# A change to a kernel

A Trainium2 kernel in raw Bass. Each change is traced through the code before it is run; then its result is given, and at the end why.

## The inputs

From the reference program:

~~~python
D_MODEL = 1024
BATCH = 1
SEQ = 512
DEPTH = 2
GRID_W = 64
CTX_LEN = 256
BRANCH_W = D_MODEL // 2
N_BRANCH = 3
M_HEADS = 4
M_DV = BRANCH_W // M_HEADS
M_DQK = M_DV // 2
M_CHUNK = 128
M_INIT = -1e30
POOL_GROUPS = 4
POOL_GC = BRANCH_W // POOL_GROUPS
POOL_WINDOWS = (2, 4, 8, 16)
NA_HEADS = 8
NA_DH = BRANCH_W // NA_HEADS
NA_KH = 8
NA_KW = 16
N_EXPERTS = 16
EXPERT_FF = D_MODEL
EC_FACTOR = 2
ROPE_BASE = 10000.0
RMS_EPS = 1e-6
N_MOD = 6
SPLIT_SIZES = (M_HEADS * M_DQK, M_HEADS * M_DQK, M_HEADS * M_DV, M_HEADS * M_DV, 4 * M_HEADS,
               POOL_GROUPS * POOL_GC, NA_HEADS * NA_DH, NA_HEADS * NA_DH, NA_HEADS * NA_DH,
               N_BRANCH * D_MODEL)
PROJ_W = sum(SPLIT_SIZES)
kernel_name = 'hybrid_mlstm_pool_natten_ecmoe_dit'
_drawn_inputs = setup_inputs
def setup_inputs(seed: int = 0) -> dict:
    key = jax.random.key(seed)
    ks = jax.random.split(key, 20)
    f32 = jnp.float32
    def nrm(k, shape, scale):
        return jax.random.normal(k, shape, f32) * scale
    D = D_MODEL
    lin = jnp.linspace(3.0, 6.0, M_HEADS, dtype=f32)
    gb_base = jnp.zeros((4, M_HEADS), f32).at[1].set(lin).at[3].set(lin)
    return {
        'x': nrm(ks[0], (BATCH, SEQ, D), 1.0),
        'c': nrm(ks[1], (BATCH, D), 1.0),
        'ctx': nrm(ks[2], (BATCH, CTX_LEN, D), 1.0),
        'c_ctx': nrm(ks[3], (D,), 1.0),
        'norm_gain': 1.0 + nrm(ks[4], (DEPTH, 4, D), 0.05),
        'ada_w': nrm(ks[5], (DEPTH, D, N_MOD * D), 0.5 * D ** -0.5),
        'ada_b': nrm(ks[6], (DEPTH, N_MOD * D), 0.02),
        'w_in': nrm(ks[7], (DEPTH, D, PROJ_W), D ** -0.5),
        'mlstm_gate_bias': gb_base[None] + nrm(ks[8], (DEPTH, 4, M_HEADS), 0.1),
        'pool_w': nrm(ks[9], (DEPTH, POOL_GROUPS, POOL_GC, POOL_GC), POOL_GC ** -0.5),
        'pool_scale': 1.0 + nrm(ks[10], (DEPTH, BRANCH_W), 0.1),
        'na_rpb': nrm(ks[11], (DEPTH, NA_HEADS, 2 * NA_KH - 1, 2 * NA_KW - 1), 0.1),
        'w_branch': nrm(ks[12], (DEPTH, N_BRANCH, BRANCH_W, D), BRANCH_W ** -0.5),
        'w_out': nrm(ks[13], (DEPTH, D, D), D ** -0.5),
        'router_w': nrm(ks[14], (DEPTH, D, N_EXPERTS), D ** -0.5),
        'w_gate': nrm(ks[15], (DEPTH, N_EXPERTS, D, EXPERT_FF), D ** -0.5),
        'w_up': nrm(ks[16], (DEPTH, N_EXPERTS, D, EXPERT_FF), D ** -0.5),
        'w_down': nrm(ks[17], (DEPTH, N_EXPERTS, EXPERT_FF, D), EXPERT_FF ** -0.5),
    }
def setup_inputs(seed=0):
    import zlib
    import numpy as np
    out = dict(_drawn_inputs(seed))
    spreads = {}
    factors = {'na_rpb': 3.789}
    for name, (base, spread) in spreads.items():
        noise = np.random.default_rng([zlib.crc32(name.encode()), seed]).standard_normal(out[name].shape)
        drawn = base * np.exp(spread * noise) if base else spread * noise
        out[name] = __import__('jax').numpy.asarray(drawn.astype(out[name].dtype))
    for name, factor in factors.items():
        out[name] = (out[name] * factor).astype(out[name].dtype)
    return out
~~~

## The kernel

This version passes the check below. Parts that the changes do not touch are left out, as marked.

~~~python
import concourse.bass as bass
from concourse import mybir
from contextlib import ExitStack
F32 = mybir.dt.float32
F32R = mybir.dt.float32r
U32 = mybir.dt.uint32
ALU = mybir.AluOpType
ACT = mybir.ActivationFunctionType
AX = mybir.AxisListType
D, S, CTX, DEPTH = 1024, 512, 256, 2
TOK = S + CTX
P = 128
KD = D // P
LT, CT = S // P, CTX // P
NT = LT + CT
BW = D // 2
KB = BW // P
MH, DV, DK = 4, 128, 64
# ... lines 19 to 23 left out
NE, FF = 16, 1024
# ... lines 25 to 64 left out
def build(nc, A, out):
    ctx = ExitStack()
    with ctx:
        def sb(name, width, dt=F32, parts=P):
            return ctx.enter_context(nc.sbuf_tensor(name, [parts, width], dt))
        made = {}
        def sem(name):
            if name not in made:
                made[name] = ctx.enter_context(nc.semaphore(name))
            return made[name]
# ... lines 75 to 78 left out
        x_raw = sb("x_sb", NT * D)[:, :]
        x_sb = x_raw.rearrange("p (t d) -> p t d", t=NT)
# ... lines 81 to 84 left out
        zone = sb("zone", ZW)
# ... lines 86 to 92 left out
        br_lo = low_r.rearrange("p (b k t) -> p b k t", b=3, k=KB)
# ... lines 94 to 100 left out
        def cut(area, off, pattern=None, width=None, parts=P, **k):
            ap = area[0:parts, off:off + width]
            return ap.rearrange(pattern, **k) if pattern else ap
# ... lines 104 to 122 left out
        at = [0]
# ... lines 124 to 137 left out
        ss, ssx, rstd = sm(NT), sm(NT), sm(NT)
# ... lines 139 to 206 left out
        grow = cut(zone, 26900, "p (s d) -> p s d", 2048, s=2)
# ... lines 208 to 213 left out
        xn = cut(zone, 12288, "p (t d) -> p t d", 6144, t=NT)
# ... lines 215 to 221 left out
        gidx = cut(zone, 25800, None, NE + 2).bitcast(U32)
        icur = cut(zone, 25820, None, 1).bitcast(U32)
        twide = cut(zone, 26100, "p (x g n) -> p x g n", 512, parts=2 * NE, x=2, g=2)
        gval = cut(zone, 25822, "p (g e) -> p g e", 2 * NE, g=2)
        sidx = cut(zone, 25854, "p (g e) -> p g e", 2 * NE, g=2).bitcast(U32)
        gcur = cut(zone, 25886, None, 2)
        iprev = cut(zone, 25888, None, 2).bitcast(U32)
# ... lines 229 to 232 left out
        gained = [cut(zone, 19456 + 1024 * i, None, 1024) for i in range(2)]
        xeT = cut(zone, 19456, "p (k c) -> p k c", 768, k=KD)
        gsil = cut(zone, 20224, None, 768)
        hidm = cut(zone, 20992, None, 768)
        hidL = cut(zone, 21760, "p (b g m) -> p b g m", 512, b=4, g=2)
        hidC = cut(zone, 22272, "p (b g m) -> p b g m", 256, b=2, g=4)
        ytm = cut(zone, 22528, None, 768)
# ... lines 240 to 245 stand in the diff
        PS = [ctx.enter_context(nc.psum_tensor(f"ps{i}", [P, 1024], F32)) for i in range(4)]
        def bank(j):
            return PS[j // 2][:, (j % 2) * 512:(j % 2) * 512 + 512]
        v_dram = [dram(f"v_dram{l}", (S, BW)) for l in range(DEPTH)]
        xn_dram = [dram(f"xn_dram{l}", (TOK, D)) for l in range(DEPTH)]
        x_dram = [dram(f"x_dram{l}", (S, D)) for l in range(DEPTH)]
        moe_dram = [dram("moe_lat", (S, D)), dram("moe_ctx", (CTX, D))]
# ... lines 253 to 256 left out
        def add(key, src, slot, pat, **k):
            filled[slot] += 1
            units[key] = (src, slot, filled[slot], pat, k)
        w_in, ada, wbr, wout = A["w_in"], A["ada_w"], A["w_branch"], A["w_out"]
        def kn512(w, c):
            return w[:, c:c + 512].rearrange("(k p) n -> p k n", p=P)
        ORDER = ((("ada", 0), 0), (("ada", 1), 1), (("ada", 2), 2), (("ada", 3), 3), (("qk", 0), 1), (("qk", 1), 2), (("v", 0), 0),
# ... lines 264 to 269 stand in the diff
        moe_base = []
        for l in range(DEPTH):
            def nxt(key, src, slot):
                add((l,) + key, src, slot, None)
# ... lines 274 to 280 stand in the diff
                    nxt(key, half_cols(*key), slot)
            for q in range(12):
                c = C_BG + 256 * q
                add((l, "bg", q), w_in[l][:, c:c + 256].rearrange("(k p) n -> p k n", p=P), 1 + q % 2, None)
# ... lines 285 to 289 left out
        SPLITS = [(name, half) for name in ("qk", "v", "o", "kn", "qn", "vn", "pu") for half in HALVES.get(name, (0, 1))] \
            + [(name, q) for q in range(12) for name in ("bg", "wb")]
        NSP = len(SPLITS)
# ... lines 293 to 307 stand in the diff
        def nt(l):
            return NT if l == 0 else LT
        def TW(l):
            return P * nt(l)
        def streams(l):
            return [(0, 0, S)] + ([(1, S, CTX)] if l == 0 else [])
        def br_hi(b):
# ... lines 315 to 319 left out
        SETS = [[(0, 0, 64, 2, 0), (1, 64, 32, 4, 512)], [(0, 0, 64, 2, 0)]]
# ... lines 321 to 331 left out
        def end_act(l, name):
            return len(END_ACT) * l + END_ACT.index(name) + 1
# ... lines 334 to 351 left out
        def _(pe):
            mm, tr = nc.tensor.matmul, nc.tensor.transpose
            def unit(key):
                src, slot, count, _, _ = units[key]
# ... lines 356 to 389 left out
            for l in range(DEPTH):
                first = l == 0
                if first:
                    pe.wait_ge(sem("stage_in"), 80 * DEPTH)
                    for j in range(DEPTH):
                        i = tr(bank(0)[:, j * P:j * P + NP_ROWS], stage[j][0:NP_ROWS, :], ident[0:NP_ROWS, 0:NP_ROWS])
                    i.then_inc(sem("stage_T"), 1)
# ... lines 397 to 419 stand in the diff
                    if k >= 4:
                        pe.wait_ge(sem("n1_dve"), n1_dve(l, "low", k - 4))
                    for t in range(NT):
                        i = tr(PS[k % 4][:, t * P:(t + 1) * P], xn[:, t, k * P:(k + 1) * P], ident)
# ... lines 424 to 461 left out
                        pe.wait_ge(sem("proj_out"), l * PER["proj_out"] + 6)
# ... lines 463 to 469 left out
                for u, name in enumerate(("qk", "v")):
                    banks = (QK_BANKS, V_BANKS)[u]
                    for half in range(2):
                        w = split_unit(l, name, half)
                        for t in range(NT):
                            if u and half == 0 and t:
                                pe.wait_ge(sem("proj_out"), l * PER["proj_out"] + t)
                            slot = 12 * u + 6 * half + t
                            if slot < 6 and slot % 2 == 0:
                                pe.wait_ge(sem("n1_dve"), n1_dve(l, "low", 4 + slot // 2))
                            if slot == 6:
                                pe.wait_ge(sem("n1_dve"), n1_dve(l, "low", KD - 1))
# ... lines 482 to 486 left out
                                i.then_inc(sem("proj"), 1)
# ... lines 488 to 503 left out
                pe.wait_ge(sem("proj_out"), (l + 1) * PER["proj_out"])
# ... lines 505 to 583 left out
                            i.then_inc(sem("oproj"), 1)
# ... lines 585 to 616 left out
                    pe.wait_ge(sem("np_out"), l * PER["np_out"] + n + 1)
# ... lines 618 to 638 left out
                def turn(n):
# ... lines 640 to 669 left out
                pe.wait_ge(sem("np_out"), l * PER["np_out"] + 2 * KB)
# ... lines 671 to 679 left out
                        pe.wait_ge(sem("np_out"), l * PER["np_out"] + 2 * KB + t - 3)
# ... lines 681 to 685 left out
                    i.then_inc(sem("np"), 1)
                released[l, "vn", 0] = ("half", l * PER["half"] + 6)
                released[l, "vn", 1] = ("np", l * PER["np"] + 2 * KB + NT)
                pe.wait_ge(sem("np_out"), (l + 1) * PER["np_out"])
# ... lines 690 to 739 left out
                        pe.wait_ge(sem("br_lo"), l * PER["br_lo"] + KB * (bi + 1))
# ... lines 741 to 833 left out
                ns = nslot[l]
# ... lines 835 to 846 left out
                def gather_T(e, add_):
                    pe.wait_ge(sem("xe_in"), l * PER["xe_in"] + 16 * e + 16 * (1 + add_))
                    pe.sem_inc(sem("turn"), 1)
                    for k in range(KD):
                        i = tr(PS[0][:, k * 128:k * 128 + ns], rows_of(k), ident[0:ns, 0:ns])
                    i.then_inc(sem("xe_T"), 1)
                gather_T(0, 0)
                pe.wait_ge(sem("early_in"), 32 * (l + 1))
                pe.wait_ge(sem("end_act"), end_act(l, "growS1"))
                def in_half(s, gi):
                    w = slot_ap(s).rearrange("p (k n) -> p k n", k=4)
                    _, c0, M, G, _ = SETS[l][gi]
# ... lines 859 to 864 left out
                def out_half(s, gi):
                    w = slot_ap(s).rearrange("p (k n) -> p k n", k=4)
                    _, _, M, G, _ = SETS[l][gi]
# ... lines 868 to 874 left out
                def place(e, t):
                    pe.wait_ge(sem("oh_add"), 4 * e + (t + 1))
                    pe.sem_inc(sem("turn"), 1)
                    for j in range(2):
# ... lines 879 to 885 stand in the diff
                            pe.wait_ge(sem("ytm"), l * PER["ytm"] + e + 1)
                            pe.sem_inc(sem("turn"), 1)
                            if not first:
                                pe.wait_ge(sem("oh"), e + 1)
                                pe.sem_inc(sem("turn"), 1)
                        for half in range(2):
# ... lines 892 to 895 left out
                            pe.sem_inc(sem("turn"), 1)
                            i = in_half(s + half, 0)
                            if not first:
                                i.then_inc(sem("unit_done"), 1)
                        if first:
                            i.then_inc(sem(("gate_L", "up_L")[s // 2]), 1)
                            for half in range(2):
                                in_half(s + half, 1).then_inc(sem("unit_done"), 1)
                    pe.wait_ge(sem("hid"), l * PER["hid"] + e + 2)
                    if not first:
                        pe.wait_ge(sem("oh_add"), 4 * e + 6)
                        pe.sem_inc(sem("turn"), 1)
# ... lines 908 to 914 stand in the diff
                        for b in range(2):
                            i = tr(bank(7)[:, b * P:(b + 1) * P], hidm[:, 512 + b * P:512 + (b + 1) * P], ident)
                        i.then_inc(sem("hid_Tc"), 1)
                    pe.wait_ge(sem("hidL"), l * PER["hidL"] + e + 1)
                    pe.sem_inc(sem("turn"), 1)
                    for s in (4, 5):
                        pe.wait_ge(w_ready(s), e * 16 + 16 * (moe_base[l][s] + 1))
                        pe.sem_inc(sem("turn"), 1)
                        i = out_half(s, 0)
                        if not first:
                            i.then_inc(sem("unit_done"), 1)
                    if first:
                        pe.wait_ge(sem("hidC"), e + 1)
# ... lines 928 to 936 stand in the diff
                        for j in range(2):
                            mm(PS[LAST_PS[t]][:, 512 * j:512 * j + 512], ident, xn[:, t, 512 * j:512 * j + 512], start=True, stop=False)
                        if t == 0:
                            pe.wait_ge(sem("ytm"), l * PER["ytm"] + NE + 1)
# ... lines 941 to 946 left out
        def _(act):
# ... lines 948 to 953 left out
            def split(l, h):
                _, slot, count, _, _ = units[(l,) + SPLITS[h]]
                act.wait_ge(w_ready(slot), 16 * count)
                A_(unit_hi(slot, ring_r), unit_lo(slot), ACT.Copy).then_inc(sem("w_hi"), 1)
# ... lines 958 to 969 left out
            for l in range(DEPTH):
# ... lines 971 to 975 left out
                def row_root(t):
                    link(A_(junk, x_sb[:, t, :], ACT.Square, accum_out=ssx[:, t:t + 1]))
                    A_(ssx[:, t:t + 1], ssx[:, t:t + 1], ACT.Sqrt, bias=epsc, scale=1.0 / D).then_inc(sem("n1_ss"), 1)
                def row_scaled(t):
                    act.wait_ge(sem("n1_dve"), n1_dve(l, "rstd", t))
                    A_(xn[:, t, :], x_sb[:, t, :], ACT.Copy, scale=rstd[:, t:t + 1]).then_inc(sem("n1_xn"), 1)
                if first:
                    act.wait_ge(sem("x_in"), 32)
                    for t in range(NT):
                        row_root(t)
                        if t in (2, 4):
                            row_scaled(t - 2)
                    row_scaled(4)
                    ada_rows(0, 0, 6)
                else:
# ... lines 991 to 997 stand in the diff
                            ada_rows(l, 0, 6)
# ... lines 999 to 1007 stand in the diff
                    A_(PS[k % 4][:, 0:S], PS[k % 4][:, 0:S], ACT.Identity, bias=cS(l, 0)[:, k, 0:1],
                       scale=cA[0][:, k, 0:1]).then_inc(sem("n1_colL"), 1)
                    act.wait_ge(sem("n1_colL"), l * KD + k + 1)
                    act.wait_ge(sem("n1_colC"), l * KD + k + 1)
                    A_(hi_r[:, k, :], PS[k % 4][:, 0:TOK], ACT.Copy).then_inc(sem("h_hi"), 1)
                split(l, 2)
                act.wait_ge(sem("narrow"), l + 1)
                A_(part, PS[3][:, 0:TOK], ACT.Copy).then_inc(sem("part"), 1)
# ... lines 1016 to 1021 left out
                for t in range(NT):
                    act.wait_ge(sem("proj"), l * PER["proj"] + t + 1)
                    if t < nt(l):
                        A_(qk_tm[:, t, 0:256], bank(QK_BANKS[t])[:, 0:256], ACT.Copy, scale=DK ** -0.5)
                    A_(qk_tm[:, t, 256:512], bank(QK_BANKS[t])[:, 256:512], ACT.Copy).then_inc(sem("proj_out"), 1)
# ... lines 1027 to 1061 left out
                    act.wait_ge(sem("proj"), l * PER["proj"] + NT + t + 1)
                    A_(v_ext[:, t, :, 0:DV], bank(V_BANKS[t]).rearrange("p (h n) -> p h n", h=MH), ACT.Copy)\
                        .then_inc(sem("proj_out"), 1)
# ... lines 1065 to 1076 left out
                for n in range(12):
                    r, c = n % 2, (FW, BWD)[n % 2][n // 2]
                    if c < nt(l):
# ... lines 1080 to 1086 left out
                        for h in range(MH):
                            x0 = 129 * (h // 2)
                            i = A_(qcs[u % 2][:, h, :], bank(2 + h % 2)[:, x0:x0 + 129], ACT.Copy,
                                   scale=xp0[:, r, 4 * (n // 2) + h:4 * (n // 2) + h + 1])
# ... lines 1091 to 1109 left out
                    act.wait_ge(sem("oproj"), l * PER["oproj"] + t + 1)
# ... lines 1111 to 1125 left out
                    act.wait_ge(sem("np"), l * PER["np"] + g + 1)
                    A_(knT[:, f, :], PS[f][:, 0:TOK], ACT.Copy).then_inc(sem("np_out"), 1)
# ... lines 1128 to 1132 left out
                    act.wait_ge(sem("np"), l * PER["np"] + g + 1)
# ... lines 1134 to 1137 left out
                        .then_inc(sem("np_out"), 1)
# ... lines 1139 to 1160 left out
                    act.wait_ge(sem("np"), l * PER["np"] + g + 1)
                    if 2 <= t < LT:
                        act.wait_ge(sem(f"v_out{t % 2}"), 32 * l + 16)
                    A_(vstage[t % 2] if t < LT else vctx[:, t - LT, :], bank(VN_BANKS[t]), ACT.Copy).then_inc(sem("np_out"), 1)
# ... lines 1165 to 1192 left out
                    A_(br_hi(b)[:, k, 0:TW(l)], brT[:, b, k, 0:TW(l)], ACT.Copy).then_inc(sem("br_hi"), 1)
# ... lines 1194 to 1211 left out
                        act.wait_ge(sem("mg_added"), l * PER["mg_added"] + n - 9)
# ... lines 1213 to 1217 left out
                        A_(wo_hi(0, n // 21), wo_lo(0, n // 21, False), ACT.Copy).then_inc(sem("br_hi"), 1)
                def wout_hi(h):
                    act.wait_ge(w_ready(1), 16 * units[l, "wout", 1][2])
                    A_(wo_hi(1, h), wo_lo(1, h, False), ACT.Copy).then_inc(sem("br_hi"), 1)
                act.wait_ge(sem("mg_added"), (l + 1) * PER["mg_added"])
# ... lines 1223 to 1277 left out
                A_(aexp[:, 0:nt(l)], aexp[:, 0:nt(l)], ACT.Exp).then_inc(sem("end_act"), 1)
# ... lines 1279 to 1281 left out
                i.then_inc(sem("end_act"), 1)
                ns = nslot[l]
                act.drain().then_inc(sem("ytm"), 1)
# ... lines 1285 to 1288 left out
                        act.wait_ge(sem("unit_done"), l * PER["unit_done"] + 6 * e + 2)
                    act.wait_ge(sem("hid"), l * PER["hid"] + e + 1)
                    A_(gsil[:, 0:512], bank(2), ACT.Silu).then_inc(sem("gsil"), 1)
                    if first:
                        act.wait_ge(sem("unit_done"), 6 * e + 2)
                        act.wait_ge(sem("hid_c"), e + 1)
                        A_(gsil[:, 512:768], bank(4)[:, 0:256], ACT.Silu).then_inc(sem("gsil_c"), 1)
                    act.wait_ge(sem("hid_T"), l * PER["hid_T"] + e + 1)
                    A_(hidL.rearrange("p b g m -> p (b g m)"), bank(6), ACT.Copy).then_inc(sem("hidL"), 1)
                    act.wait_ge(sem("iprev"), l * PER["iprev"] + e + 1)
                    if first:
                        act.wait_ge(sem("ig_free"), e + 1)
                    act.wait_ge(sem("unit_done"), l * PER["unit_done"] + 6 * e + 6)
# ... lines 1302 to 1304 left out
                    i.then_inc(sem("ytm"), 1)
# ... lines 1306 to 1332 left out
        def _(dve):
# ... lines 1334 to 1339 left out
            def ada_cols(l, g, b):
                dve.wait_ge(sem("ada_T"), 3 * l + g + 1)
                src = bank(b).rearrange("p (u q m) -> p u q m", u=4, q=4)[:, :, :, 0:2]
                V.tensor_tensor(modc[l][:, 16 * g:16 * g + 16, :].rearrange("p (u q) s -> p u q s", u=4), src,
                                pcol[l][:, 48 + 16 * g:64 + 16 * g].rearrange("p (u q) -> p u q", u=4)
                                .unsqueeze(3).to_broadcast([P, 4, 4, 2]), ALU.add).then_inc(sem("ada_read"), 1)
# ... lines 1346 to 1350 left out
            def first_scale(l, b):
# ... lines 1352 to 1354 left out
                link(V.tensor_tensor(src[:, 2:4], src[:, 2:4], pcol[l][:, 56:64].rearrange("p (u q) -> p u q", u=2)
                                     .unsqueeze(3).to_broadcast([P, 2, 4, 2]), ALU.add))
                link(V.tensor_tensor(cA[0].rearrange("p (u q) s -> p u q s", u=2), src[:, 2:4],
                                     gcol[:, 0, :].rearrange("p (u q) -> p u q", u=2).unsqueeze(3).to_broadcast([P, 2, 4, 2]), ALU.mult))
            def out_gain(l, i):
# ... lines 1360 to 1373 stand in the diff
            link(V.memset(csil, 0.0))
            V.memset(gw, 0.0)
# ... lines 1376 to 1383 left out
            for l in range(DEPTH):
                first = l == 0
                if first:
                    dve.wait_ge(sem("stage_T"), 1)
                    for j in range(DEPTH):
                        link(V.tensor_copy(pcol[j], bank(0)[:, j * P:j * P + NP_ROWS]))
                        for i in range(2):
                            scale_b = pcol[j][:, 56 + 24 * i:64 + 24 * i]
                            link(V.tensor_scalar(scale_b, scale_b, 1.0, None, ALU.add))
                    dve.sem_inc(sem("set_up"), 1)
                def row_scaled(t):
# ... lines 1395 to 1408 stand in the diff
                    row_scaled(NT - 1)
                ada_cols(l, 0, 7)
                first_scale(l, 7)
                dve.sem_inc(sem("n1_dve"), 1)
                def low_parts(k):
                    dve.wait_ge(sem("h_hi"), l * PER["h_hi"] + k + 1)
                    if k == 0 and not first:
                        dve.wait_ge(sem("x_out"), 16 * LT)
                    V.tensor_tensor(lo_r[:, k, :], PS[k % 4][:, 0:TOK], hi_r[:, k, :].bitcast(F32), ALU.subtract)\
                        .then_inc(sem("n1_dve"), 1)
                for k in range(KD):
                    dve.wait_ge(sem("n1_T"), l * KD + k + 1)
                    V.tensor_scalar(PS[k % 4][:, S:TOK], PS[k % 4][:, S:TOK], cA[0][:, k, 1:2], cS(l, 0)[:, k, 1:2],
                                    ALU.mult, ALU.add).then_inc(sem("n1_colC"), 1)
# ... lines 1423 to 1473 left out
                for t in range(LT):
                    dve.wait_ge(sem("proj_out"), l * PER["proj_out"] + t + 1)
                    qk = qk_tm[:, t, :].rearrange("p (h d) -> p h d", d=DK)
# ... lines 1477 to 1634 left out
                    dve.wait_ge(sem("br_hi"), l * PER["br_hi"] + KB * b + k + 1)
                    V.tensor_tensor(br_lo[:, b, k, 0:TW(l)], brT[:, b, k, 0:TW(l)], br_hi(b)[:, k, 0:TW(l)].bitcast(F32), ALU.subtract)\
                        .then_inc(sem("br_lo"), 1)
# ... lines 1638 to 1663 left out
                    dve.wait_ge(sem("br_hi"), l * PER["br_hi"] + 15 + h)
# ... lines 1665 to 1718 left out
                dve.wait_ge(sem("end_act"), end_act(l, "aexp"))
# ... lines 1720 to 1755 left out
                ns = nslot[l]
# ... lines 1757 to 1767 left out
                def modulate(tag_e):
                    ps = PS[0][:, :].rearrange("p (k c) -> p k c", k=KD)
                    for s, c0, cw in [(0, 0, 64)] + ([(1, 64, 32)] if first else []):
                        V.tensor_tensor(xeT[:, :, c0:c0 + cw], ps[:, :, c0:c0 + cw],
                                        eA[:, :, s:s + 1].to_broadcast([P, KD, cw]), ALU.mult)
                    dve.drain()
                    for s, c0, cw in [(0, 0, 64)] + ([(1, 64, 32)] if first else []):
                        i = V.tensor_tensor(xeT[:, :, c0:c0 + cw], xeT[:, :, c0:c0 + cw],
                                            eS[:, :, s:s + 1].to_broadcast([P, KD, cw]), ALU.add)
                    i.then_inc(sem("xeT"), 1)
                dve.drain().then_inc(sem("hid"), 1)
                if first:
                    dve.drain().then_inc(sem("hid_c"), 1)
                dve.wait_ge(sem("xe_T"), l * PER["xe_T"] + 1)
                V.tensor_copy(icur[0:ns, :], gidx[0:ns, 1:2]).then_inc(sem("icur"), 1)
# ... lines 1783 to 1791 left out
                if not first:
                    for x in range(2):
                        dve.wait_ge(sem(f"xn_out{x}"), l * PER["xn_out"] + 8 * nt(l))
                    V.memset(xn[:, 0:LT, :], 0.0)
                    V.memset(ytm[:, 0:512], 0.0)
                    V.memset(oh, 0.0)
# ... lines 1798 to 1816 stand in the diff
                        dve.wait_ge(sem("up_L"), e + 1)
                    else:
                        dve.wait_ge(sem("unit_done"), l * PER["unit_done"] + 6 * e + 4)
                    dve.wait_ge(sem("gsil"), l * PER["gsil"] + e + 1)
                    V.tensor_tensor(hidm[:, 0:512], gsil[:, 0:512], bank(3), ALU.mult).then_inc(sem("hid"), 1)
                    if first:
                        dve.wait_ge(sem("unit_done"), 6 * e + 4)
                        dve.wait_ge(sem("gsil_c"), e + 1)
                        V.tensor_tensor(hidm[:, 512:768], gsil[:, 512:768], bank(5)[:, 0:256], ALU.mult)\
# ... lines 1826 to 1834 stand in the diff
                        dve.wait_ge(sem("last_sq"), t + 1)
                        V.tensor_tensor(gained_last[t % 2], PS[LAST_PS[t]][:, :], grow[:, 0, :], ALU.mult)
                        dve.wait_ge(sem("n3_ss"), l * PER["n3_ss"] + t + 1)
                        link(V.reciprocal(rstd[:, t:t + 1], ss[:, t:t + 1]))
                        V.scalar_tensor_tensor(x_sb[:, t, :], gained_last[t % 2], rstd[:, t:t + 1], x_sb[:, t, :],
                                               ALU.mult, ALU.add).then_inc(sem("x_tile"), 1)
        @block.gpsimd
        def _(pool):
            G = nc.gpsimd
            def split(l, h, parts=1):
                slot = units[(l,) + SPLITS[h]][1]
                if h < 2:
                    pool.wait_ge(w_ready(slot), 16 * units[(l,) + SPLITS[h]][2])
                    G.tensor_copy(unit_hi(slot, ring_r), unit_lo(slot)).then_inc(sem("p_hi"), 1)
                    pool.wait_ge(sem("p_hi"), 2 * l + h + 1)
                else:
                    pool.wait_ge(sem("w_hi"), l * (NSP - 2) + h - 1)
                w = 2048 // parts
                for x in range(parts):
                    i = G.tensor_tensor(unit_lo(slot, ring_r)[:, x * w:x * w + w], unit_lo(slot)[:, x * w:x * w + w],
                                        unit_hi(slot, ring_r)[:, x * w:x * w + w].bitcast(F32), ALU.subtract)
                i.then_inc(sem("w_lo"), 1)
# ... lines 1857 to 1865 stand in the diff
                def masked(u):
                    r, c = outs[u]
                    pool.wait_ge(sem(f"U_in{u % 3}"), 16 * (4 * l + u // 3 + 1))
# ... lines 1869 to 1871 left out
                def weighted(n):
# ... lines 1873 to 1875 left out
                    G.tensor_tensor(vws[n % 2], v_ext[:, (FW, BWD)[r][st]], xp1[:, r, 4 * st:4 * st + 4].unsqueeze(2)
                                    .to_broadcast([P, MH, 129]), ALU.mult).then_inc(sem("m_vw"), 1)
                for u in range(3):
                    masked(u)
                pool.wait_ge(sem("proj_out"), (l + 1) * PER["proj_out"])
# ... lines 1881 to 1901 left out
                            pool.wait_ge(sem("np_out"), l * PER["np_out"] + 2 * KB + t + 1)
# ... lines 1903 to 1933 left out
                            .then_inc(sem("mg_added"), 1)
                    if n in (19, 21):
                        h = n // 21
                        pool.wait_ge(sem("br_hi"), l * PER["br_hi"] + 13 + h)
# ... lines 1938 to 1950 left out
                ns = nslot[l]
                for x in range(2):
                    pool.wait_ge(sem(f"xn_out{x}"), l * PER["xn_out"] + 8 * nt(l))
# ... lines 1954 to 1956 left out
                def gather():
                    G.indirect_dma_start(xe[0:ns, :], None, xn_dram[l][0:TW(l), :],
                                         bass.IndirectOffsetOnAxis(ap=icur[0:ns, 0:1], axis=0)).then_inc(sem("xe_in"), 16)
                gather()
                if first:
# ... lines 1962 to 1971 stand in the diff
                        pool.sem_inc(sem("turn"), 1)
                        for g, (_, _, M, parts, c) in enumerate(SETS[l]):
                            W = D // parts
                            G.indirect_dma_start(moe_dram[g].rearrange("t (j n) -> (t j) n", n=W),
                                                 bass.IndirectOffsetOnAxis(ap=iprev[:, g:g + 1], axis=0),
                                                 ytm[:, c:c + W], None, compute_op=ALU.add).then_inc(sem(("y_lat", "y_ctx")[g]), 16)
                        for x in ("y_lat", "y_ctx"):
# ... lines 1979 to 1984 stand in the diff
            last = [None] * 6
            def load(key):
                src, slot, count, _, _ = units[key]
                if last[slot]:
                    sp.wait_ge(sem(last[slot][0]), last[slot][1])
                nk = src.shape[1]
                dst = slot_ap(slot)[:, 0:nk * src.shape[2]]
                sp.dma_start(dst.rearrange("p (k n) -> p k n", k=nk), src).then_inc(w_ready(slot), 16)
                last[slot] = released[key]
            for l in range(DEPTH):
# ... lines 1995 to 2090 left out
                for s in range(6):
                    if s < 3:
                        sp.wait_ge(sem(last[s][0]), last[s][1])
                    elif s == 4:
                        for x in range(2):
                            sp.wait_ge(sem(f"xn_out{x}"), l * PER["xn_out"] + 8 * nt(l))
                        sp.wait_ge(sem("logit"), l * PER["logit"] + nt(l))
                        if l > 0:
                            hold(1)
                        sp.wait_ge(sem("xe_in"), l * PER["xe_in"] + 16)
                    if s in (0, 2):
                        w = exp_src[s][0]
                        sp.dma_start(slot_ap(s)[:, 0:2048].rearrange("p (k n) -> p k n", k=2),
                                     rows_src(w[l][0:1, 0:512, :])[:, 0:2, :]).then_inc(w_ready(s), 16)
                    else:
# ... lines 2106 to 2111 stand in the diff
                        sp.sem_inc(sem("turn"), 1)
                        expert_unit(e, s)
                if l == 0:
                    with sp.Fori(1, NE) as e:
                        refill(e)
                else:
# ... lines 2118 to 2122 left out
                        at_e = held + 1
                    with sp.Fori(at_e, NE) as e:
                        refill(e)
# ... lines 2126 to 2141 stand in the diff
                        sp.wait_ge(sem("x_tile"), l * PER["x_tile"] + t + 1)
                        sp.dma_start(x_dram[l + 1][t * P:(t + 1) * P, :], x_sb[:, t, :]).then_inc(sem("x_out"), 16)
            for t in range(LT):
                sp.wait_ge(sem("x_tile"), (DEPTH - 1) * PER["x_tile"] + t + 1)
                sp.dma_start(out[0, t * P:(t + 1) * P, :], x_sb[:, t, :]).then_inc(sem("out"), 16)
            sp.wait_ge(sem("out"), 16 * LT)
_INS = ["x", "c", "ctx", "c_ctx", "norm_gain", "ada_w", "ada_b", "w_in", "mlstm_gate_bias", "pool_w", "pool_scale",
        "w_branch", "w_out", "router_w", "w_gate", "w_up", "w_down"]
def kernel(**inputs):
# ... lines 2151 to 2154 left out
    arrays = {n: np.ascontiguousarray(inputs[n]) for n in _INS}
    rpb = np.asarray(inputs["na_rpb"])
    wide = np.zeros(rpb.shape[:3] + (RPW,), rpb.dtype)
    wide[..., 16:16 + rpb.shape[3]] = rpb
# ... lines 2159 to 2164 stand in the diff
    build(nc, args, out)
    r = run_bass_kernel_spmd(nc, [{f"in_{n}": a for n, a in arrays.items()}], core_ids=[0])
    return r.results[0]["out_0_dram"]
~~~

## The check

Each version is built for the chip and then run in the instruction-level simulator with its race detector on. The run must end, and the outputs must be finite and agree with the reference within bounds. A version can fail by a data race, a semaphore race, a deadlock, NaN or inf, wrong values, a read of memory that it has not written, or a refusal by the build. The simulator fills memory that was never written with NaN and refuses most reads of bytes that still belong to an earlier tile.

## Change 1, to the kernel above

~~~diff
--- before.py
+++ after.py
@@ -240,6 +240,9 @@
         oh = cut(zone, 23296, None, S)
         iota = cut(zone, 28976, None, S)
         idxf, idx1 = cut(zone, 26620, None, NE), cut(zone, 26640, None, 1)
+        iota0 = cut(zone, 28976, None, S + 2 * CTX)
+        oh0 = cut(zone, 30000, None, S + 2 * CTX)
+        idx0 = cut(zone, 26640, None, 2)
         HOT_BANKS = ((4, 5), (7, 6))
         LAST_PS = (2, 3, 0, 1)
         HELD = ((3, ((zone, 29744, 3), (x_raw, 4096, 1))), (5, ((x_raw, 5120, 1), (zone, 16384, 2), (zone, 27928, 1))))
@@ -264,6 +267,7 @@
                  (("v", 1), 1), (("ada", 4), 2), (("ada", 5), 0), (("ada", 6), 1), (("ada", 7), 2), (("ada", 8), 0), (("o", 0), 1),
                  (("ada", 9), 2), (("ada", 10), 0), (("ada", 11), 2), (("o", 1), 0), (("kn", 1), 2), (("kn", 0), 1), (("qn", 0), 0),
                  (("qn", 1), 2), (("vn", 0), 1), (("vn", 1), 0), (("pu", 0), 2), (("pu", 1), 0))
+        ORDER_1 = ((("qk", 0), 1), (("ada", 0), 0), (("ada", 1), 2), (("ada", 2), 3), (("ada", 3), 4), (("qk", 1), 2)) + ORDER[6:]
         ADA_STEP = {0: 4, 1: 5, 2: 6, 4: 7, 5: 8, 7: 9, 8: 10, 10: 11}
         O_BANKS = (6, 7, 0, 1, 2, 3)
         KN_ORDER = ((3, 0, 1, 2), (1, 3, 0, 2))
@@ -274,7 +278,7 @@
             def half_cols(name, half):
                 c = dict(qk=C_QK, v=C_V, o=C_O, kn=C_KN, qn=C_QN, vn=C_VN, pu=C_PU)[name]
                 return w_in[l][512 * half:512 * half + 512, c:c + 512].rearrange("(k p) n -> p k n", p=P)
-            for key, slot in ORDER:
+            for key, slot in (ORDER, ORDER_1)[l]:
                 if key[0] == "ada":
                     nxt(("ada", l, key[1]), kn512(ada[l], 512 * key[1]), slot)
                 else:
@@ -293,15 +297,17 @@
         PER = dict(half=7, h_hi=8, x_back=80, hss=1, hroot=1, m_nd=12, m_qcs=12, logit=6, wa_hi=7, wa_lo=7, x_new=6, x_T=6, xT_a=6, xT_d=6, xst=6, rstx=6, route=6, lg4=6, n3_ss=6, x_tile=6, xn_out=48, pu=4, pw_in=16, rope=4,
                    qk_tr=6, qkT=6, m_s=12, m_qc=12, m_sd=12, m_num=12,
                    m_um=12, m_D=12, m_kv=10, m_vw=10, m_C=10, m_hs=6, mg_mm=24, mg_sg=24, mg_free=24,
-                   mg_added=15, unit_done=96, br_hi=16, br_lo=12, gsil=16, hid=17, hid_T=16, hidL=16, icur=17, iprev=16, ig_free=17, xe_T=17, xeT=17, y_T=16,
-                   yfm=32, ytm=17, xe_in=288, y_added=512, proj=12, proj_out=12, np=14, np_out=14, oproj=6,
+                   mg_added=15, unit_done=96, br_hi=16, br_lo=12, gsil=16, hid=17, hid_T=16, hidL=16, icur=16, iprev=16, ig_free=17, xe_T=16, xeT=16, y_T=16,
+                   yfm=32, ytm=17, xe_in=256, y_added=512, proj=12, proj_out=12, np=14, np_out=14, oproj=6,
                    osig=6, hfin=6, mT=6, mtr=6, tab_in=256, a_bm=16, a_s=48, a_exp=48, a_max=48, a_tr=48, a_rec=24,
                    a_pT0=24, a_pT1=24, a_pv=24, a_B=12, a_fin=12, pup=4, pin=4, pmap=4, y=6, yss=12)
         def w_ready(s):
             return sem(f"w_ready{s}")
         released = {}
         def n1_dve(l, what, n):
-            return 18 * l + {"rstd": n + n // 2 + 1, "xn": n + n // 2 + 2, "scale": 10, "low": 11 + n}[what]
+            if l:
+                return 18 + {"rstd": n + 1, "scale": 7, "low": 8 + n}[what]
+            return {"rstd": n + n // 2 + 1, "xn": n + n // 2 + 2, "scale": 10, "low": 11 + n}[what]
         WA_ORDER = (0, 1, None, 2, 3, 4, 5)
         def wa(l, t):
             return PER["wa_lo"] * l + WA_ORDER.index(t) + 1
@@ -397,23 +403,44 @@
                     pe.wait_ge(sem("csil"), 1)
                 def early_columns(tiles=range(NT)):
                     for t in tiles:
-                        if t % 2:
+                        if not first:
+                            pe.wait_ge(sem("n1_xn"), 3 + t + 1)
+                        elif t % 2:
                             pe.wait_ge(sem("n1_dve"), n1_dve(l, "xn", t))
                         else:
-                            pe.wait_ge(sem("n1_xn"), l * 3 + t // 2 + 1)
+                            pe.wait_ge(sem("n1_xn"), t // 2 + 1)
                         for k in range(3):
                             i = tr(PS[k][:, t * P:(t + 1) * P], xn[:, t, k * P:(k + 1) * P], ident)
                             if t == NT - 1:
                                 i.then_inc(sem("n1_T"), 1)
+                def last_rows(t):
+                    if t >= 3:
+                        pe.wait_ge(sem("seam_add"), t - 2)
+                    if t < LT:
+                        for j in range(2):
+                            i = mm(PS[t % 3][:, 512 * j:512 * j + 512], oh0[64 * j:64 * j + 64, t * P:(t + 1) * P],
+                                   ytm[64 * j:64 * j + 64, 0:512], start=True, stop=True)
+                    else:
+                        for j in range(4):
+                            r0, c0 = 64 * (j // 2), t * P + CTX * (j % 2)
+                            i = mm(PS[t % 3][:, 256 * j:256 * j + 256], oh0[r0:r0 + 64, c0:c0 + P],
+                                   ytm[r0:r0 + 64, 512:768], start=True, stop=True)
+                    i.then_inc(sem("seam_mm"), 1)
                 for j in range(4):
                     if first and j == 2:
                         early_columns()
-                    if not first and j == 3:
-                        early_columns(range(2))
+                    if not first and j == 1:
+                        pe.wait_ge(sem("ytm"), PER["ytm"])
+                        pe.wait_ge(sem("seam_oh"), 1)
+                        for t in range(3):
+                            last_rows(t)
+                    if not first and j == 2:
+                        for t in range(3, NT):
+                            last_rows(t)
                     ada_unit(l, j, 6)
                 ada_columns(l, 0, 7)
                 if not first:
-                    early_columns(range(2, NT))
+                    early_columns()
                 for k in range(3, KD):
                     if k == 3:
                         pe.wait_ge(sem("n1_dve"), n1_dve(l, "scale", 0))
@@ -879,7 +906,7 @@
                         i = mm(bank(HOT_BANKS[t % 2][j]), oh[64 * j:64 * j + 64, t * P:(t + 1) * P],
                                ytm[64 * j:64 * j + 64, 0:512], start=True, stop=True)
                     i.then_inc(sem("oh_mm"), 1)
-                with pe.Fori(0, NE) as e:
+                def expert(e, more):
                     pe.wait_ge(sem("xeT"), l * PER["xeT"] + e + 1)
                     for s in (0, 2):
                         if s == 2:
@@ -908,7 +935,8 @@
                     for b in range(4):
                         i = tr(bank(6)[:, b * P:(b + 1) * P], hidm[:, b:512:4] if near_rows(l) else hidm[:, b * P:(b + 1) * P], ident)
                     i.then_inc(sem("hid_T"), 1)
-                    gather_T(e, 1)
+                    if more:
+                        gather_T(e, 1)
                     if first:
                         pe.wait_ge(sem("hid_c"), e + 2)
                         pe.sem_inc(sem("turn"), 1)
@@ -928,9 +956,12 @@
                         pe.sem_inc(sem("turn"), 1)
                         for s in (4, 5):
                             out_half(s, 1).then_inc(sem("unit_done"), 1)
+                with pe.Fori(0, NE - 1) as e:
+                    expert(e, True)
+                expert(NE - 1, False)
                 if not first:
                     pe.wait_ge(sem("oh_add"), 4 * NE + 2)
-                    pe.wait_ge(sem("xeT"), l * PER["xeT"] + NE + 1)
+                    pe.wait_ge(sem("xeT"), l * PER["xeT"] + NE)
                     for t in range(LT):
                         if t == 3:
                             pe.wait_ge(sem("ytm"), l * PER["ytm"] + NE + 1)
@@ -991,7 +1022,7 @@
                     A_(amx, epsc, ACT.Sqrt)
                     for t in range(NT + 1):
                         if t < NT:
-                            act.wait_ge(sem(f"moe_in{t}"), 16)
+                            act.wait_ge(sem("seam_add"), t + 1)
                             link(A_(junk, xn[:, t, :], ACT.Square, accum_out=ss[:, t:t + 1]))
                             A_(ss[:, t:t + 1], ss[:, t:t + 1], ACT.Sqrt, bias=epsc, scale=1.0 / D).then_inc(sem("n3_ss"), 1)
                         if t == 5:
@@ -999,9 +1030,6 @@
                         if t:
                             act.wait_ge(sem("x_tile"), t)
                             row_root(t - 1)
-                        if t in (3, 5):
-                            row_scaled(t - 3)
-                    row_scaled(4)
                 act.wait_ge(sem("n1_dve"), n1_dve(l, "scale", 0))
                 for k in range(KD):
                     act.wait_ge(sem("n1_T"), l * KD + k + 1)
@@ -1360,14 +1388,15 @@
                 gcol = pcol[l][:, 16:48].rearrange("p (g k) -> p g k", g=4)
                 link(V.tensor_tensor(cG[i], modc[l][:, 24 * i + 16:24 * i + 24, :],
                                      gcol[:, 2 * i + 1, :].unsqueeze(2).to_broadcast([P, 8, 2]), ALU.mult))
+            def last_added(t):
+                if t == 0:
+                    dve.wait_ge(sem("moe_in"), 16 * NT)
+                dve.wait_ge(sem("seam_mm"), t + 1)
+                V.tensor_tensor(xn[:, t, :], xn[:, t, :], PS[t % 3][:, :], ALU.add).then_inc(sem("seam_add"), 1)
             def add_experts(l, t):
-                if l == 0:
-                    dve.wait_ge(sem(f"moe_in{t}"), 16)
-                if t == 0:
-                    dve.drain()
-                V.tensor_tensor(gained[t % 2], xn[:, t, :], grow[:, t // LT, :], ALU.mult)
                 dve.wait_ge(sem("n3_ss"), l * PER["n3_ss"] + t + 1)
                 link(V.reciprocal(rstd[:, t:t + 1], ss[:, t:t + 1]))
+                dve.wait_ge(sem("seam_gain"), t + 1)
                 V.scalar_tensor_tensor(x_sb[:, t, :], gained[t % 2], rstd[:, t:t + 1], x_sb[:, t, :], ALU.mult, ALU.add)\
                     .then_inc(sem("x_tile"), 1)
                 dve.wait_ge(sem("x_tile"), l * PER["x_tile"] + t + 1)
@@ -1395,14 +1424,16 @@
                     dve.wait_ge(sem("n1_ss"), l * NT + t + 1)
                     V.reciprocal(rstd[:, t:t + 1], ssx[:, t:t + 1]).then_inc(sem("n1_dve"), 1)
                     dve.wait_ge(sem("n1_dve"), n1_dve(l, "rstd", t))
-                    if t % 2:
+                    if first and t % 2:
                         V.tensor_scalar(xn[:, t, :], x_sb[:, t, :], rstd[:, t:t + 1], None, ALU.mult).then_inc(sem("n1_dve"), 1)
                 if first:
                     for t in range(NT):
                         row_scaled(t)
                 else:
-                    dve.wait_ge(sem("end_act"), end_act(l - 1, "growS1"))
+                    last_added(0)
                     for t in range(NT):
+                        if t + 1 < NT:
+                            last_added(t + 1)
                         add_experts(l - 1, t)
                         if t:
                             row_scaled(t - 1)
@@ -1798,19 +1829,26 @@
                     dve.drain().then_inc(sem("oh"), 1)
                     dve.drain().then_inc(sem("oh_add"), 2)
                     dve.wait_ge(sem("fills_in"), 16 * NT + 16)
-                with dve.Fori(0, NE) as e:
+                def expert(e, col, more):
                     ng = len(SETS[l])
                     if first:
+                        if not more:
+                            V.tensor_copy(idx0, sidx[:, 0:2, col].rearrange("p g o -> p (g o)"))
+                            dve.wait_ge(sem("iota0_in"), 16)
+                            dve.drain()
+                            V.tensor_scalar(oh0[:, 0:S], iota0[:, 0:S], idx0[:, 0:1], None, ALU.is_equal)
+                            V.tensor_scalar(oh0[:, S:], iota0[:, S:], idx0[:, 1:2], None, ALU.is_equal)\
+                                .then_inc(sem("seam_oh"), 1)
                         dve.wait_ge(sem("ig_free"), e + 1)
-                        V.tensor_copy(gcur[:, 0:ng], gval[:, 0:ng, bass.ds(e, 1)].rearrange("p g o -> p (g o)"))
-                        V.tensor_copy(iprev[:, 0:ng], sidx[:, 0:ng, bass.ds(e, 1)].rearrange("p g o -> p (g o)"))\
+                        V.tensor_copy(gcur[:, 0:ng], gval[:, 0:ng, col].rearrange("p g o -> p (g o)"))
+                        V.tensor_copy(iprev[:, 0:ng], sidx[:, 0:ng, col].rearrange("p g o -> p (g o)"))\
                             .then_inc(sem("iprev"), 1)
                     else:
                         dve.wait_ge(sem("ytm"), l * PER["ytm"] + e + 1)
-                        V.tensor_copy(gcur[:, 0:1], gval[:, 0, bass.ds(e, 1)]).then_inc(sem("iprev"), 1)
+                        V.tensor_copy(gcur[:, 0:1], gval[:, 0, col]).then_inc(sem("iprev"), 1)
                         for t in range(LT):
                             placed(e, t)
-                        V.tensor_copy(idx1, idxf[:, bass.ds(e, 1)])
+                        V.tensor_copy(idx1, idxf[:, col])
                         dve.drain()
                         V.tensor_scalar(oh, iota, idx1, None, ALU.is_equal).then_inc(sem("oh"), 1)
                     if first:
@@ -1826,9 +1864,13 @@
                             .then_inc(sem("hid_c"), 1)
                         dve.wait_ge(sem("hid_Tc"), e + 1)
                         V.tensor_copy(hidC.rearrange("p b g m -> p (b g m)"), bank(7)[:, 0:256]).then_inc(sem("hidC"), 1)
-                    dve.wait_ge(sem("xe_T"), l * PER["xe_T"] + e + 2)
-                    V.tensor_copy(icur[0:ns, :], gidx[0:ns, bass.ds(e + 2, 1)]).then_inc(sem("icur"), 1)
-                    modulate(e)
+                    if more:
+                        dve.wait_ge(sem("xe_T"), l * PER["xe_T"] + e + 2)
+                        V.tensor_copy(icur[0:ns, :], gidx[0:ns, bass.ds(e + 2, 1)]).then_inc(sem("icur"), 1)
+                        modulate(e)
+                with dve.Fori(0, NE - 1) as e:
+                    expert(e, bass.ds(e, 1), True)
+                expert(NE - 1, slice(NE - 1, NE), False)
                 if not first:
                     dve.wait_ge(sem("end_act"), end_act(l, "growS1"))
                     for t in range(LT):
@@ -1857,9 +1899,22 @@
             pool.wait_ge(sem("const_in"), 16)
             for l in range(DEPTH):
                 first = l == 0
+                split(l, 0)
                 if not first:
-                    pool.wait_ge(sem("n1_dve"), n1_dve(l, "xn", NT - 1))
-                split(l, 0)
+                    def gain(t):
+                        pool.wait_ge(sem("seam_add"), t + 1)
+                        if t >= 2:
+                            pool.wait_ge(sem("x_tile"), t - 1)
+                        G.tensor_tensor(gained[t % 2], xn[:, t, :], grow[:, t // LT, :], ALU.mult).then_inc(sem("seam_gain"), 1)
+                    def row_scaled(t):
+                        pool.wait_ge(sem("n1_dve"), n1_dve(l, "rstd", t))
+                        G.tensor_scalar(xn[:, t, :], x_sb[:, t, :], rstd[:, t:t + 1], None, ALU.mult).then_inc(sem("n1_xn"), 1)
+                    pool.wait_ge(sem("end_act"), end_act(l - 1, "growS1"))
+                    for t in range(NT + 2):
+                        if t < NT:
+                            gain(t)
+                        if t >= 2:
+                            row_scaled(t - 2)
                 for h in range(1, 4):
                     split(l, h)
                 outs = scan_outputs(l)
@@ -1962,10 +2017,11 @@
                     pool.drain().then_inc(sem("ig_free"), 1)
                 pool.wait_ge(sem("icur"), l * PER["icur"] + 1)
                 gather()
-                with pool.Fori(0, NE) as e:
-                    pool.wait_ge(sem("icur"), l * PER["icur"] + e + 2)
-                    pool.sem_inc(sem("turn"), 1)
-                    gather()
+                def expert(e, more):
+                    if more:
+                        pool.wait_ge(sem("icur"), l * PER["icur"] + e + 2)
+                        pool.sem_inc(sem("turn"), 1)
+                        gather()
                     if first:
                         pool.wait_ge(sem("iprev"), e + 1)
                         pool.wait_ge(sem("ytm"), e + 2)
@@ -1979,6 +2035,10 @@
                             pool.wait_ge(sem(x), 16 * e + 16)
                             pool.sem_inc(sem("turn"), 1)
                         pool.sem_inc(sem("ig_free"), 1)
+                with pool.Fori(0, NE - 2) as e:
+                    expert(e, True)
+                if first:
+                    expert(NE - 2, False)
                 pool.wait_ge(sem("xe_in"), (l + 1) * PER["xe_in"])
         @block.sync
         def _(sp):
@@ -2106,6 +2166,8 @@
                         expert_unit(0, s)
                 if near_rows(l):
                     sp.dma_start(iota, A["iota"]).then_inc(sem("fills_in"), 16)
+                else:
+                    sp.dma_start(iota0, A["iota0"]).then_inc(sem("iota0_in"), 16)
                 def refill(e, n=6):
                     for s in range(n):
                         sp.wait_ge(sem("unit_done"), l * PER["unit_done"] + 6 * e + (s - 5))
@@ -2126,16 +2188,14 @@
                 for s in range(6):
                     last[s] = ("unit_done", l * PER["unit_done"] + 6 * NE - 5 + s)
                 if l + 1 < DEPTH:
-                    for j in range(3):
+                    load((l + 1, "qk", 0))
+                    load((l + 1, "ada", l + 1, 0))
+                    for t in range(NT):
+                        if t % LT == 0:
+                            sp.wait_ge(sem(("y_lat", "y_ctx")[t // LT]), 16 * (NE - 1))
+                        sp.dma_start(xn[:, t, :], moe_dram[t // LT][t % LT * P:(t % LT + 1) * P, :]).then_inc(sem("moe_in"), 16)
+                    for j in range(1, 4):
                         load((l + 1, "ada", l + 1, j))
-                if l == 0:
-                    for t in range(nt(l)):
-                        if t % LT == 0:
-                            sp.wait_ge(sem(("y_lat", "y_ctx")[t // LT]), 16 * NE)
-                        sp.dma_start(xn[:, t, :], moe_dram[t // LT][t % LT * P:(t % LT + 1) * P, :]).then_inc(sem(f"moe_in{t}"), 16)
-                if l + 1 < DEPTH:
-                    load((l + 1, "ada", l + 1, 3))
-                    load((l + 1, "qk", 0))
                     load_vectors(l + 1)
                     load((l + 1, "qk", 1))
                     for t in range(LT):
@@ -2159,6 +2219,10 @@
     arrays["rpb"] = wide
     arrays["tables"] = constants()
     arrays["iota"] = np.tile(np.arange(S, dtype=np.float32)[None], (P, 1))
+    lat = 2 * np.arange(S)[None] + (np.arange(P) // 64)[:, None]
+    cx = 4 * np.arange(CTX)[None] + (np.arange(P) // 32)[:, None]
+    odd = ((np.arange(P) // 32) % 2)[:, None]
+    arrays["iota0"] = np.concatenate([lat, np.where(odd, -1, cx), np.where(odd, cx, -1)], 1).astype(np.float32)
     arrays["zeros"] = np.zeros((P, D), np.float32)
     args = {n: nc.dram_tensor(f"in_{n}", a.shape, F32, kind="ExternalInput").ap() for n, a in arrays.items()}
     out = nc.dram_tensor("out_0_dram", (1, S, D), F32, kind="ExternalOutput").ap()
~~~

### Trace

1. The hunks in order.
 - Names: `iota0` at zone 28976..30000, `oh0` at 30000..31024, `idx0` at 26640..26642.
 - `ORDER_1`: layer 1 puts ada 0..3 in slots 0, 2, 3, 4, with qk 0 first.
 - `PER`: icur, xe_T and xeT become 16, xe_in becomes 256. `n1_dve` loses its "xn" counts in layer 1.
 - PE: `last_rows` into PS[0..2], `early_columns` moved after `ada_columns`, experts as 15 looped plus one static, the last without `gather_T`.
 - ACT: waits on `seam_add`, no `row_scaled` in layer 1.
 - DVE: `last_added`, a static last expert, `oh0` built in layer 0.
 - Pool: `gain` and `row_scaled`, split 0 first, 15 scatters in layer 0.
 - SP: iota0 load, new load order, y waits of 240, one `moe_in`.
 - Host: the iota0 table.

2. Layout. S + 2*CTX = 1024, so the areas are adjacent. HELD names zone 29744 with three pieces. An ada unit is k=8 by 512 = 4096 words per slot, so four pieces are 1024 each, and that area already reaches 32816. `oh0` therefore fits. `hold(0)` runs only for l > 0, far after the last use of `oh0`. `grow` ends at 28948. Other tenants of 30000..31024 late in layer 0, if any, stand in omitted lines.

3. Table against index. The scatter views moe_dram as "(t j) n": latent row 2t + j with j = p // 64, context row 4t + j with j = p // 32. The host has `2*arange(S) + p//64` and `4*arange(CTX) + p//32`, with -1 in the foreign half. For t=4 in `last_rows`, j=1 gives r0=0, c0=512+256=768, the second context block, which matches only odd groups, partitions 32..63, and writes columns 256..511. Then j=2 gives r0=64, c0=512, partitions 64..95, columns 512..767. For t=5 and j=3, c0=896 and c0+P=1024, the last column. The mapping is right. U32 to fp32 is exact for values up to 1023.

4. PSUM in `last_rows`. Do two row tiles meet in one bank? Latent j=0 and j=1 go to the two banks of PS[t%3]. Context j=0,1 share a bank and rows 0..63; j=2,3 share the other and rows 64..127. The second start in a bank clears bits, not data, as the Trainium skill's PSUM page says, and nothing accumulates. K=64 at partitions 0 and 64 is the form `place` already uses.

5. Gather counts. DVE increments icur once in the preamble and once in each of e=0..14, total 16. Pool gathers once, again after icur >= 1, then for e=0..13 after e+2, up to 15. That is 16 gathers, xe_in 256. PE asks 16*14+32 = 256 at e=14. xe_T and xeT: one plus 15 = 16. PE at e=15 asks xeT 16, and the layer 1 end asks l*16+NE. At e=14 DVE copies gidx column 16, inside NE+2, after xe_T 16, so the last gather has already read icur. All agree.

6. Scatter counts. ig_free: one drain plus 15 increments = 16. DVE and ACT at e=15 wait for 16. Pool scatters e=0..13 in the loop and 14 statically, so y_lat and y_ctx reach 240, and SP waits 16*15. Thus expert 15's ytm is written after scatter 14 has finished reading. PE waits `PER["ytm"]` = 17, the drain plus 16 experts. Nothing overwrites ytm before `last_rows` reads it in the printed lines; omitted SP lines cannot be judged.

7. DMA into xn now runs while expert 15 computes. Does it hit live weights? Layer 1 keeps xn[:, 0:LT] accumulating beside expert slots 4 and 5, so the slots do not lie there. Tiles 4 and 5 (16384..18432) are HELD space in layer 1 while gathers run, so xe is not there. Readers of xn in layer 0 ended at `xn_out` and `logit`, which SP waited for at s == 4.

8. Banks at the seam. PS[0] was last read by `modulate(14)`, covered by xeT 16. Banks 2 to 5 are covered by hid, hid_c and ytm 17. `last_rows(3)` waits seam_add 1, that is, the read of PS[0]; t=5 waits 3. DVE takes one PSUM input per instruction.

9. `early_columns` in layer 1: tile 0 writes PS[0..2] after n1_xn 4, which needs only rstd 0, and DVE issues that at t=1, before `last_added(3)`. Can it overwrite unread expert rows? PE first runs `ada_columns(l, 0, 7)`. ACT makes the rows in `ada_rows(l, 0, 6)` under `if t == 5:`, after `seam_add` 6, so every `last_added` has read its bank. The wait inside `ada_columns` is in left-out lines; it transposes those rows, so the same helper needs that wait in layer 0 too. The `n1_dve` scale wait sits later, so this order rests on the helper.

10. Progress of the seam.
 - DVE: last_added(0), (1), add_experts(0), which needs n3_ss 1 from ACT and seam_gain 1 from Pool; both need seam_add 1 only.
 - t=1: last_added(2), add_experts(1), row_scaled(0) needs n1_ss; ACT runs row_root(0) after x_tile 1 and seam_add 2.
 - Pool: gain 0, 1, gain 2 (seam_add 3, x_tile 1), row_scaled(0), gain 3 (x_tile 2), and so on.
 - Middle, t=4: DVE's row_scaled(3) needs row_root(3), which ACT does at its t=4 after seam_add 5, given at DVE's t=3.
 - Last: gain(5) needs x_tile 4; ACT at t=5 runs ada_rows, needing PE units 2 and 3. PE's last_rows(5) needs seam_add 3 only. Row 5 follows x_tile 6.
 - No cycle appears. SP loads ada 1 to 3 after the moe reads, which wait only on y 240.

11. Buffers of the seam. `gained` overlaps xeT, gsil and hidm (19456..21504); seam_add 1 follows ytm 17, so those are finished. gain(t) reuses a half after x_tile t-1, meaning tile t-2 is consumed. Pool's overwrite of xn tile t waits rstd t, which follows n3_ss and x_tile for that tile. The Pool read of xn is covered too, since x_tile for that tile follows seam_gain.

12. Loads. `load` order qk 0, ada 0, ada 1, ada 2, ada 3, qk 1 equals `ORDER_1`. Slot 4 waits unit_done 95 and PE reads it before n1_T, so before hi_r is written. A split uses a 2048-word unit in a 4096-word slot, so qk 0's split in slot 1 need not reach ada 3. The `moe_base` lines are left out, but it is indexed per slot. Pool's early split waits w_ready(1), on a slot released by unit_done 92.

13. Forecast: no failing line was found. The riskiest access is `early_columns` over PS[0..2]; it is closed by `act.wait_ge(sem("seam_add"), t + 1)` ahead of `ada_rows`. Residual risk is a race with unseen users of 30000..31024 or ytm early in layer 1. A pass is expected.

Verdict before the run: it passes the check (chance of passing: 73 in 100).

### Result

The version passed the check. It also gave the right result on a Trainium2 chip.

## Why change 1 passed

A near version failed with a data race:

~~~text
PsumBankConflict: PSUM bank conflict (core 0): PE WRITE(ps1) and the earlier PE WRITE(ps1) both use PSUM bank 2, partitions 0-31, and nothing orders them: the earlier instruction is PE instruction #7097 and engine PE is only synchronized with PE instructions through #7060. PSUM collision: two Tensor Engine matmuls from different row tiles (stationary operands at SBUF partitions 0 and 32, tiling mode 32x128) write the same PSUM bank quadrant (partitions 0-127 and 0-127) without ordering. The PE array runs different row tiles of one tiling mode concurrently; on trn2 this is NRT error 1004 (PSUM_COLLISION) at 4 or more fp32 columns per matmul and silently wrong sums at 1-2 columns.
[cut]
~~~

From that version to this one:

~~~diff
--- before.py
+++ after.py
@@ -241,6 +241,6 @@
         iota = cut(zone, 28976, None, S)
         idxf, idx1 = cut(zone, 26620, None, NE), cut(zone, 26640, None, 1)
-        iota0 = cut(zone, 28976, None, TOK)
-        oh0 = cut(zone, 29744, None, TOK)
+        iota0 = cut(zone, 28976, None, S + 2 * CTX)
+        oh0 = cut(zone, 30000, None, S + 2 * CTX)
         idx0 = cut(zone, 26640, None, 2)
         HOT_BANKS = ((4, 5), (7, 6))
@@ -423,6 +423,7 @@
                     else:
                         for j in range(4):
-                            i = mm(PS[t % 3][:, 256 * j:256 * j + 256], oh0[32 * j:32 * j + 32, t * P:(t + 1) * P],
-                                   ytm[32 * j:32 * j + 32, 512:768], start=True, stop=True)
+                            r0, c0 = 64 * (j // 2), t * P + CTX * (j % 2)
+                            i = mm(PS[t % 3][:, 256 * j:256 * j + 256], oh0[r0:r0 + 64, c0:c0 + P],
+                                   ytm[r0:r0 + 64, 512:768], start=True, stop=True)
                     i.then_inc(sem("seam_mm"), 1)
                 for j in range(4):
@@ -1837,5 +1838,5 @@
                             dve.drain()
                             V.tensor_scalar(oh0[:, 0:S], iota0[:, 0:S], idx0[:, 0:1], None, ALU.is_equal)
-                            V.tensor_scalar(oh0[:, S:TOK], iota0[:, S:TOK], idx0[:, 1:2], None, ALU.is_equal)\
+                            V.tensor_scalar(oh0[:, S:], iota0[:, S:], idx0[:, 1:2], None, ALU.is_equal)\
                                 .then_inc(sem("seam_oh"), 1)
                         dve.wait_ge(sem("ig_free"), e + 1)
@@ -2221,5 +2222,6 @@
     lat = 2 * np.arange(S)[None] + (np.arange(P) // 64)[:, None]
     cx = 4 * np.arange(CTX)[None] + (np.arange(P) // 32)[:, None]
-    arrays["iota0"] = np.concatenate([lat, cx], 1).astype(np.float32)
+    odd = ((np.arange(P) // 32) % 2)[:, None]
+    arrays["iota0"] = np.concatenate([lat, np.where(odd, -1, cx), np.where(odd, cx, -1)], 1).astype(np.float32)
     arrays["zeros"] = np.zeros((P, D), np.float32)
     args = {n: nc.dram_tensor(f"in_{n}", a.shape, F32, kind="ExternalInput").ap() for n, a in arrays.items()}
~~~

The easiest place to break was the context half of `last_rows`, where expert 15's rows, in four 32-partition groups, become token rows by one-hot matmuls into PS[t % 3].

The near version took `oh0[32 * j:32 * j + 32, ...]`. With 256-column outputs, j=0 and j=1 write the two halves of one bank from stationary operands at partitions 0 and 32. The message names that pair of starts, PSUM bank 2 and ps1, which is t=4 (4 % 3 = 1), and nothing orders the two writes. The rule, in the message and on the PSUM skill page: different row tiles of one tiling mode may not write one bank and quadrant at once.

The passing version takes `r0, c0 = 64 * (j // 2), t * P + CTX * (j % 2)`. Both matmuls of a bank now start at the same partition, 0 for columns 0..511 and 64 for columns 512..1023, so row tile and bank go together. Each 64-row operand spans two groups; `np.where(odd, -1, cx)` and its partner put -1 in the foreign group, which equals no index, so it contributes zero. That doubles the context columns, hence `S + 2 * CTX` and `oh0` at 30000.

The trace in hindsight. Steps 3 and 4 decided it: step 4 asked "do two row tiles meet in one bank?" and closed it with rows 0..63 and 64..127 in separate banks; step 3 checked the -1 table.

Step 2's "`grow` ends at 28948" can be recounted: `cut(zone, 26900, ..., 2048, s=2)` ends at 26900 + 2048 = 28948, so that holds. Recounts of 15 scatters (`y_lat` and `y_ctx` reach 240), xe_in 256 and n1_dve 15 hold too. 

Step 9 rested on the left-out wait in `ada_columns`, step 12 on left-out `moe_base`, steps 2 and 6 on unseen tenants of 30000..31024 and `ytm`. The pass shows no race there in the simulated run; the chip result was right as well.

To carry over. When a change splits a matmul by contraction rows, list for each PSUM bank the start partition of every operand writing it; unordered writes from different row tiles of one tiling mode into one bank and quadrant collide.
